# A change to a kernel

A Trainium2 kernel in raw Bass. Each change is traced through the code before it is run; then its result is given, and at the end why.

## The inputs

From the reference program:

~~~python
D_MODEL = 1024
BATCH = 1
SEQ = 512
DEPTH = 1
DEC_BATCH = 8
DEC_SEQ = 4
PAST_LEN = 4096
PAGE_SIZE = 128
N_META = 16
MIX_WIDTH = D_MODEL
GDN_WIDTH = MIX_WIDTH // 2
CONF_WIDTH = MIX_WIDTH - GDN_WIDTH
GDN_HEAD_DIM = 128
GDN_HEADS = GDN_WIDTH // GDN_HEAD_DIM
GDN_CONV = 4
GDN_CHUNK = 64
QKV_WIDTH = 3 * GDN_WIDTH
CONF_CONV = 31
IN_WIDTH = QKV_WIDTH + GDN_WIDTH + 2 * GDN_HEADS + 2 * CONF_WIDTH
N_KEYS = 128
N_EXPERTS = N_KEYS * N_KEYS
PEER_HEADS = 8
PEER_KEY_DIM = 128
PEER_TOPK = 16
PEER_BLOCK = 128
DT_MIN = 0.001
DT_MAX = 0.1
EPS = 1e-6
kernel_name = 'gdn_conformer_peer_hybrid_step'
_drawn_inputs = setup_inputs
def setup_inputs(seed: int = 0) -> dict:
    key = jax.random.key(seed)
    ks = jax.random.split(key, 24)
    f32 = jnp.float32
    def nrm(k, shape, scale):
        return scale * jax.random.normal(k, shape, f32)
    dt = jnp.exp(jax.random.uniform(ks[7], (DEPTH, GDN_HEADS), f32, math.log(DT_MIN), math.log(DT_MAX)))
    return {
        'x_prompt': nrm(ks[0], (BATCH, SEQ, D_MODEL), 1.0),
        'x_sample': nrm(ks[1], (DEC_BATCH, DEC_SEQ, D_MODEL), 1.0),
        'state_gdn': nrm(ks[2], (DEPTH, DEC_BATCH, GDN_HEADS, GDN_HEAD_DIM, GDN_HEAD_DIM), 0.05),
        'state_qkv_conv': nrm(ks[3], (DEPTH, DEC_BATCH, GDN_CONV - 1, QKV_WIDTH), 1.0),
        'state_conf_conv': nrm(ks[4], (DEPTH, DEC_BATCH, CONF_CONV - 1, CONF_WIDTH), 1.0),
        'meta_tokens': nrm(ks[5], (N_META, D_MODEL), 1.0),
        'norm_mix_w': 1.0 + nrm(ks[6], (DEPTH, D_MODEL), 0.02),
        'w_in': nrm(ks[8], (DEPTH, D_MODEL, IN_WIDTH), D_MODEL ** -0.5),
        'conv_qkv_w': nrm(ks[9], (DEPTH, GDN_CONV, QKV_WIDTH), GDN_CONV ** -0.5),
        'a_log': jnp.log(jax.random.uniform(ks[10], (DEPTH, GDN_HEADS), f32, 1.0, 16.0)),
        'dt_bias': dt + jnp.log(-jnp.expm1(-dt)),
        'gdn_norm_w': 1.0 + nrm(ks[11], (DEPTH, GDN_HEAD_DIM), 0.02),
        'conf_dw_w': nrm(ks[12], (DEPTH, CONF_CONV, CONF_WIDTH), CONF_CONV ** -0.5),
        'conf_dw_b': nrm(ks[13], (DEPTH, CONF_WIDTH), 0.02),
        'conf_ln_w': 1.0 + nrm(ks[14], (DEPTH, CONF_WIDTH), 0.02),
        'conf_ln_b': nrm(ks[15], (DEPTH, CONF_WIDTH), 0.02),
        'w_out': nrm(ks[16], (DEPTH, MIX_WIDTH, D_MODEL), MIX_WIDTH ** -0.5),
        'norm_ffn_w': 1.0 + nrm(ks[17], (DEPTH, D_MODEL), 0.02),
        'w_query': nrm(ks[18], (DEPTH, D_MODEL, PEER_HEADS * 2 * PEER_KEY_DIM), D_MODEL ** -0.5),
        'sub_keys': nrm(ks[19], (DEPTH, PEER_HEADS, 2, N_KEYS, PEER_KEY_DIM), PEER_KEY_DIM ** -0.5),
        'expert_u': nrm(ks[20], (DEPTH, N_EXPERTS, D_MODEL), D_MODEL ** -0.5),
        'expert_v': nrm(ks[21], (DEPTH, N_EXPERTS, D_MODEL), PEER_HEADS ** -0.5),
        'final_norm_w': 1.0 + nrm(ks[22], (D_MODEL,), 0.02),
    }
def setup_inputs(seed=0):
    import zlib
    import numpy as np
    out = dict(_drawn_inputs(seed))
    spreads = {}
    factors = {'gdn_norm_w': 36.311,
     'conf_ln_w': 29.482,
     'conf_ln_b': 30.477,
     'final_norm_w': 22.467,
     'norm_ffn_w': 16.386}
    for name, (base, spread) in spreads.items():
        noise = np.random.default_rng([zlib.crc32(name.encode()), seed]).standard_normal(out[name].shape)
        drawn = base * np.exp(spread * noise) if base else spread * noise
        out[name] = jnp.asarray(drawn.astype(out[name].dtype))
    for name, factor in factors.items():
        out[name] = (out[name] * factor).astype(out[name].dtype)
    return out
~~~

## The kernel

This version passes the check below. Parts that the changes do not touch are left out, as marked.

~~~python
from contextlib import ExitStack
import numpy as np
import concourse.bass as bass
from concourse import mybir
F32 = mybir.dt.float32
F32R = mybir.dt.float32r
U32 = mybir.dt.uint32
BF16 = mybir.dt.bfloat16
ALU = mybir.AluOpType
ACT = mybir.ActivationFunctionType
AX = mybir.AxisListType
P = 128
D = 1024
KT = D // P
META, SEQ, NSEQ, STEPS = 16, 512, 8, 4
TP = META + SEQ
TS = NSEQ * STEPS
NT = TP + TS
TB = 112
NTB = NT // TB
HALF = NT // 2
HEADS, DH = 4, 128
QC, CC = 4, 31
QKV, GW, CW = 1536, 512, 512
NQ, NG = QKV // P, CW // P
INW = QKV + GW + 2 * HEADS + 2 * CW
QEXT = (QC - 1) + TP
QSEG = (QC - 1) + STEPS
CEXT = (CC - 1) + TP
CSEG = (CC - 1) + STEPS
PH, KD, NK, TOPK = 8, 128, 128, 16
# ... lines 32 to 82 left out
class Steps:
    def __init__(self, sem, counts):
        self.sem, self.counts, self.n = sem, counts, 0
    def op(self, ins, *name):
        ins.then_inc(self.sem, 1)
        self.n += 1
        if name:
            self.counts[name] = self.n
        return ins
    def now(self, eng):
        if self.n:
            eng.wait_ge(self.sem, self.n)
    def wait(self, eng, *name):
        eng.wait_ge(self.sem, self.counts.get(name, 1))
def linear_blocks():
    z0, ab0 = QKV, QKV + GW
    v0 = ab0 + 2 * HEADS
    blocks = [("ab", 0, [("in", ab0, P)])]
    blocks += [("qkv", i, [("in", WB * i, WB)]) for i in range(QKV // WB)]
    glu = [("glu", c, [("in", v0 + P * c, P), ("in", v0 + CW + P * c, P)]) for c in range(NG)]
    z = [("z", i, [("in", z0 + WB * i, WB)]) for i in range(GW // WB)]
    blocks[1:1] = [glu[0]]
    blocks += [glu[1], z[0], z[1], glu[3], glu[2]]
    blocks += [("out", i, [("out", WB * i, WB)]) for i in range(D // WB)]
    blocks += [("query", i, [("query", WB * i, WB)]) for i in range(2 * PH * KD // WB)]
# ... lines 108 to 113 stand in the diff
def build(nc, ins, outs, counts):
    (x_prompt, x_sample, state_gdn, state_qkv, state_conf, meta, norm_mix_w, w_in, conv_qkv_w, a_log,
     dt_bias, gdn_norm_w, conf_dw_w, conf_dw_b, conf_ln_w, conf_ln_b, w_out, norm_ffn_w, w_query,
     sub_keys, expert_uT, expert_u, expert_v, final_norm_w) = ins
# ... lines 118 to 125 left out
    with ctx:
        def at(name, shape, dt, word):
            return nc.alloc_sbuf_tensor_at(name, shape, dt, offset=base + 4 * word)
# ... lines 129 to 131 left out
        def place(name, shape, dt=F32, region="all"):
            words = int(np.prod(shape[1:])) * mybir.dt.size(dt) // 4
            words = -(-words // 8) * 8
            t = at(name, shape, dt, used[region])
            used[region] += words
            assert used[region] <= room
            return t
# ... lines 139 to 148 left out
        seq_of = place("seq_of", [TS, NSEQ])
        ones = place("ones", [P, P])
        iota = place("iota", [P, P])
        cols = place("cols", [P, 61])
        dwcols = place("dwcols", [P, CC * NG])
# ... lines 154 to 156 left out
        xT = place("xT", [P, 2, KT, NT], F32R)
# ... lines 158 to 168 left out
        qext = place("qext", [P, 2, QEXT + NSEQ * QSEG], region="m")
        w_g = used["m"]
        used["m"] += -(-(CEXT + NSEQ * CSEG) // 8) * 8
        gext = [at(f"gext{i}", [P, CEXT + NSEQ * CSEG], F32, w)
                for i, w in enumerate((w_g, w_wrow, raws + 3 * KT * WB, raws + 3 * KT * WB + D))]
        gate = place("gate", [P, NT], region="m")
        qkvT = place("qkvT", [P, NQ, NT], region="m")
        cT = place("cT", [P, NG, NT], region="m")
        abT = at("abT", [2 * HEADS, NT], F32, used["m"] - NT)
        zT = place("zT", [P, HEADS, NT], region="m")
# ... lines 179 to 185 stand in the diff
        WQ = place("WQ", [P, HEADS, NSEQ, 2 * STEPS], region="m")
        gls = place("gls", [P, NSEQ, HEADS], region="m")
        gm = place("gm", [TS, NSEQ, HEADS], region="m")
        gdn0 = used["m"]
        used["c"] = gdn0
        crow = place("crow", [61, P], region="c")
        dwrow = place("dwrow", [CC * NG, P], region="c")
# ... lines 193 to 198 stand in the diff
            B = {}
            for name, shape in (("KH", [P, HEADS, DH]), ("KHT", [P, HEADS, P]), ("KE", [P, HEADS, DH]),
                                ("RA", [P, HEADS, 2, DH]), ("RB", [P, HEADS, 2, DH])):
                B[name] = place(f"{name}_{i}", shape, region=region)
            B["M"] = [place(f"M{m}_{i}", [P, HEADS, P], region=region) for m in range(8)]
# ... lines 204 to 207 left out
        assert used["d1"] <= w_xT + 2 * KT * NT
# ... lines 209 to 231 left out
        eqx = at("eqx", [P, 2 * PH, 2 * NT], BF16, w_xT)
# ... lines 233 to 242 left out
        SS = [at(f"SS{i}", [P, NSEQ, DH], F32, raws + KT * WB + 1024 * i) for i in range(HEADS)]
        CN = at("CN", [TB, 2, CW], F32, raws + 3 * KT * WB)
        lnst = at("lnst", [TB, NTB, 6 + 2 + 2], F32, late + 1088)
        sqb = [at(f"sqb{i}", [P, NT], F32, m0 + 512 + 1024 * i) for i in range(2)]
        RA2 = at("RA2", [P, 3 * CW], F32, raws)
        KTM = at("KTM", [TS, NSEQ * DH], F32, gdn0 + 512 * 3)
        ONB = [at(f"ONB{i}", [P, HEADS, DH], F32, raws + 3 * KT * WB + D + 512 * i) for i in range(2)]
        RA3 = at("RA3", [CC - 1 + TS, CW], F32, late + 1176 + 832)
# ... lines 251 to 275 left out
        V = Steps(sem("vector_done"), counts.setdefault("V", {}))
        A = Steps(sem("scalar_done"), counts.setdefault("A", {}))
        T = Steps(sem("tensor_done"), counts.setdefault("T", {}))
        G = Steps(sem("gpsimd_done"), counts.setdefault("G", {}))
# ... lines 280 to 303 left out
        nb = len(BLOCKS)
        first = {k: next(b for b in range(nb) if BLOCKS[b][0] == k) for k in ("ab", "out", "query")}
        raw_count = []
        for b in range(nb):
            raw_count.append(len(BLOCKS[b][2]) + (raw_count[b - 4] if b >= 4 else 0))
# ... lines 309 to 329 left out
        for n, _ in groups(0) + groups(SAMPLE):
# ... lines 331 to 340 left out
        def turn(n, ci):
            if ci >= LN:
                return LN_AT[n][0] + LN_AT[n][1] * (ci - LN), ci
            if n in ON_STEP:
                return ON_FIRST[ci] + ON_STEP[n], ci
# ... lines 346 to 361 stand in the diff
                pass
        GROUPS = sorted([(n, ci, e) for ci in range(LN) for n, e in groups(ci) if n != "sw"]
                        + [(n, LN + t, e) for t in range(NTB) for n, e in (("cs", V), ("cn", V), ("ln", A))],
                        key=lambda x: turn(x[0], x[1]))
        RING = [4, 5, 6, 7, 0, 1, 2]
        WHERE = {(n, ci): i for i, (n, ci, _) in enumerate(GROUPS)}
# ... lines 368 to 390 left out
        def unit_read(eng, u):
            b = max(b for b in range(nb) if UNIT0[b] <= u)
            (V if BLOCKS[b][0] == "out" else A).wait(eng, "unit", u)
        def rows(i, c, ci, width):
            return tok[0:c, i, ci, :].unsqueeze(2).to_broadcast([c, HEADS, width])
        def ostore(ci):
            if ci < 4:
                return qkvT[:, 2 * HEADS:3 * HEADS, CHUNKS[ci][0]:CHUNKS[ci][0] + P]
            return OS[0:CHUNKS[ci][1], ci - 4]
        SC_AB, SC_CUM, SC_QK = 2, 5, first["out"] - HEADS
        assert SET[SAMPLE] == 0
        for i in range(2):
            of_set = [ci for ci in FIRST if SET[ci] == i]
            for a, b in zip(of_set, of_set[1:]):
                assert turn("o1" if a == SAMPLE else "su", a)[0] < FIRST[b]
# ... lines 406 to 415 stand in the diff
            def load_rows(dst, s):
                sp.dma_start(dst[0:META, 0, :], meta).then_inc(s[0], 16)
                for t in range(NTB):
                    lo, hi = max(t * TB - META, 0), min((t + 1) * TB - META, SEQ)
                    r0 = META if t == 0 else 0
                    sp.dma_start(dst[r0:r0 + hi - lo, t, :], x_prompt[0, lo:hi, :]).then_inc(s[t], 16)
                sp.dma_start(dst[TB - TS:TB, NTB - 1, :], x_sample.rearrange("b s d -> (b s) d")
                             ).then_inc(s[NTB - 1], 16)
            def load_rows2(dst, s):
                sp.dma_start(dst[:, 0, :], x_prompt[0, 0:TSP, :]).then_inc(s, 16)
                sp.dma_start(dst[0:DB, 1:ND, :],
                             x_prompt[0, TSP:TSP + (ND - 1) * DB, :].rearrange("(t p) d -> p t d", p=DB)
                             ).then_inc(s, 16)
                sp.dma_start(dst[0:LASTP, ND, :], x_prompt[0, SEQ - LASTP:SEQ, :]).then_inc(s, 16)
                sp.dma_start(dst[LASTP:DB, ND, :], x_sample.rearrange("b s d -> (b s) d")).then_inc(s, 16)
# ... lines 431 to 434 left out
            def mixer_io():
                sp.dma_start(conf_sample[0][:, 0:CC - 1 - STEPS, :], state_conf[0][:, STEPS:CC - 1, :]
                             ).then_inc(out_done, 16)
                for hh in range(HEADS):
                    V.wait(sp, "low", first["out"] + hh // 2)
# ... lines 440 to 442 left out
                sp.dma_start(qkv_prompt[0, 0], RA2[0:QC - 1, 0:QKV]).then_inc(out_done, 16)
                for s in range(1, STEPS):
                    sp.dma_start(qkv_sample[0][:, s - 1, :],
                                 RA2[QC - 1 + s:QC - 1 + s + STEPS * (NSEQ - 1) + 1:STEPS, 0:QKV]
                                 ).then_inc(out_done, 16)
                sp.dma_start(conf_prompt[0, 0], RA3[0:CC - 1, :]).then_inc(out_done, 16)
                sp.dma_start(conf_sample[0][:, CC - 1 - STEPS:, :], RA3[CC - 1:, :]).then_inc(out_done, 16)
                V.wait(sp, "su", SAMPLE - 1)
                sp.dma_start(gdn_prompt[0, 0].rearrange("h k v -> k h v"), state[:]).then_inc(out_done, 16)
                sp.wait_ge(out_done, 16 * 8)
# ... lines 453 to 459 stand in the diff
                    load_rows2(h, h_in)
                    load_row(norm_ffn_w, row_in[1])
                if b == first["out"] + 3:
                    sp.dma_start(keysrow[:], sub_keys[0].rearrange("h p k d -> k (h p) d")).then_inc(keys_in, 16)
                if b in (first["out"] + 4, first["out"] + 5):
                    for hh in (2 * (b - first["out"] - 4), 2 * (b - first["out"] - 4) + 1):
# ... lines 466 to 468 left out
                    sp.wait_ge(ss_out, 32 * (b - first["out"] - 3))
                if b >= 4:
                    V.wait(sp, "low", b - 4)
                at_ = 0
                for name, c0, n in BLOCKS[b][2]:
# ... lines 474 to 476 left out
                if b == first["query"] + 5:
# ... lines 478 to 482 left out
            def load_pair(m):
                slot = (m + 1) % 4
                if m < 4:
                    V.wait(sp, "low", nb - 1 - (nb - 1 - slot) % 4)
# ... lines 487 to 490 left out
                if m < NK // 2:
                    src = expert_uT[2 * m:2 * m + 2].rearrange("k p t e -> p k (t e)")
                else:
                    src = Vw[:, 2 * m - NK:2 * m - NK + 2, :]
                sp.dma_start(RAWP[:, slot], src).then_inc(pair_in[slot], 16)
# ... lines 496 to 560 left out
        def _(pool):
            n = 0
            for dst, src in (
# ... lines 564 to 573 left out
                pool.dma_start(dst, src).then_inc(small_in, 16)
                n += 1
            assert n == 10
            def op(ins, *name):
                G.op(ins, *name)
                G.now(pool)
# ... lines 580 to 600 left out
            within(same_s[:], STEPS, 0.0, True)
            op(pool.memset(seq_of[:], 1.0))
            within(seq_of[:], STEPS, 0.0, False)
            op(pool.tensor_copy(tri_s[:], tri[0:TS, 0:TS]))
            within(tri_s[:], STEPS, 0.0, True)
            op(pool.tensor_copy(neg_s[:], neg[0:TS, 0:TS]))
            within(neg_s[:], STEPS, -BIG, True)
            op(pool.tensor_copy(pos_s[:], pos[0:TS, 0:TS]))
            within(pos_s[:], STEPS, BIG, True)
            op(pool.iota(iota[:], pattern=[[1, P]], base=0, channel_multiplier=0,
                         allow_small_or_imprecise_dtypes=True), "masks")
            T.wait(pool, "xT", 1, NTB - 1, 1)
            V.wait(pool, "xn", 1, NTB - 1)
            op(pool.memset(qext[:, :, 0:QC - 1], 0.0))
            op(pool.memset(gext[0][:, 0:CC - 1], 0.0))
# ... lines 616 to 641 stand in the diff
                    in_offset=bass.IndirectOffsetOnAxis(ap=idx[:, s_ % PAIRS:s_ % PAIRS + 1], axis=0)
                ).then_inc(rowg_in[s_ % 4], 16)
            for n in range(NK):
                pool.wait_ge(u_high, n + 1)
# ... lines 646 to 648 left out
                for s_ in GATHER_AT.get(n, ()):
# ... lines 650 to 661 left out
        def _(pe):
            mm = pe.matmul
            G.wait(pe, "ident")
            def constants():
                pe.wait_ge(small_in, 160)
                pe.transpose(bank[4][:, 0:61], crow[:], ident[0:61, 0:61])
                T.op(pe.transpose(bank[4][:, 128:128 + CC * NG], dwrow[:], ident[0:CC * NG, 0:CC * NG]), "cols")
                for c in range(NQ):
                    last = pe.transpose(bank[5][:, 24 * c:24 * c + 24], sqkv[:, P * c:P * c + P], ident[0:24, 0:24])
                T.op(last, "sqT")
                for c in range(NG):
# ... lines 673 to 675 left out
                T.op(last, "scT")
# ... lines 677 to 687 left out
            def linear(b, between=lambda n: None):
                kind, _, parts = BLOCKS[b]
                V.wait(pe, "low", b)
# ... lines 691 to 709 left out
            def scalars(b):
                if b == SC_AB:
                    unit_read(pe, UNIT0[first["ab"] + 1] - 1)
                    V.wait(pe, "scT")
# ... lines 714 to 744 left out
            V.wait(pe, "ab")
# ... lines 746 to 763 left out
            def tile(ci):
# ... lines 765 to 849 left out
                if s_:
                    for hh in range(HEADS):
# ... lines 852 to 855 left out
                        for q in range(NSEQ):
# ... lines 857 to 866 left out
                else:
# ... lines 868 to 873 left out
                    each("qs", lambda b2, i, hh: mm(b2[0:c, i * P:(i + 1) * P], qkvT[:, hh, c0:c0 + c],
# ... lines 875 to 884 left out
                                                          ident[0:c, 0:c]), c, (V, "onb"))
            def ln_tile(ci):
                t = ci - LN
                if ci == ROOTS:
# ... lines 889 to 897 stand in the diff
                                            ident[:])
                    T.op(last, n, ci)
                yield "ln"
                V.wait(pe, "cn", ci)
                free_bank("ln", ci)
                for c in range(NG):
# ... lines 904 to 906 left out
            side_by_side(tile, ln_tile)
            T.counts["mixer", "last"] = T.n
# ... lines 909 to 922 left out
            for b in range(first["out"], first["query"] - 1):
                linear(b)
                sample_state(b - first["out"] + 1)
            def last_out(n):
# ... lines 927 to 933 left out
                for t in {2: (0,), 3: (1,), 4: (2, 3, 4)}.get(n, ()):
# ... lines 935 to 937 left out
            linear(first["query"] - 1, last_out)
            unit_read(pe, UNIT0[first["query"]] - 1)
            V.wait(pe, "xlow", 2, NTP - 1, 1)
            def score(ct):
                unit_read(pe, UNIT0[first["query"]] + 2 * ct + 1)
# ... lines 943 to 948 left out
            for b in range(first["query"], nb):
                linear(b)
                i = b - first["query"]
# ... lines 952 to 1018 left out
        def _(act):
            def fn(out, in_, f, *name, **kw):
                return A.op(act.activation(out, in_, f, **kw), *name)
# ... lines 1022 to 1027 left out
            def square(k, t):
# ... lines 1029 to 1035 left out
                A.now(act)
# ... lines 1037 to 1040 left out
            def xhigh(k, t):
                c0, n = tile_rows(k, t)
                for i in range(2):
                    T.wait(act, "xT", k, t, i)
                    fn(xT[:, 0, 4 * i:4 * i + 4, c0:c0 + n],
                       norm_bank(k, t, i)[:, 0:4 * n].rearrange("p (k n) -> p k n", k=4), ACT.Copy,
                       "xhigh", k, t, i)
            def seqs(ap):
                return ap.rearrange("p (q s) -> p q s", q=NSEQ)
            def evacuate(b):
                kind, i, _ = BLOCKS[b]
                for u in range(UNIT0[b], UNIT0[b + 1]):
# ... lines 1053 to 1055 left out
                    src = bk[:, 0:HALF]
                    cols_ = slice(half * HALF, (half + 1) * HALF)
                    T.wait(act, "unit", u)
                    if kind == "ab":
                        fn(abT[:, cols_], bk[0:2 * HEADS, 0:HALF], ACT.Copy, "unit", u)
                    elif kind == "z":
                        fn(zT[:, 2 * i + m, cols_], src, ACT.Silu, "unit", u)
                    elif kind == "query":
# ... lines 1064 to 1066 left out
                        fn(qT[:, ct % 2, half * PHALF:(half + 1) * PHALF], bk[:, 0:PHALF], ACT.Copy, "unit", u)
                    elif kind == "qkv":
                        c = 2 * i + m
                        e = c % 2
                        if half == 0:
                            if c >= 2:
                                V.wait(act, "qconv", c - 2)
                            fn(qext[:, e, QC - 1:QC - 1 + HALF], src, ACT.Copy, "unit", u)
                        else:
                            k = TP - HALF
                            x = seqs(qext[:, e, QEXT:])
                            fn(qext[:, e, QC - 1 + HALF:QEXT], bk[:, 0:k], ACT.Copy)
                            fn(x[:, :, QC - 1:], seqs(bk[:, k:HALF]), ACT.Copy)
                            if c == 0:
                                V.wait(act, "sqT")
                            fn(x[:, :, 0:QC - 1], seqs(sqT[:, c, :]), ACT.Copy)
                            fn(qtail[:, c, :], bk[:, k - (QC - 1):HALF], ACT.Copy, "unit", u)
                    elif kind == "glu":
                        if n == 0 and i == 1:
                            V.wait(act, "xn", 1, NTB - 1)
                        if n == 0 and i >= 2:
                            V.wait(act, "low", first["out"] - 2)
                        k = TP - HALF
                        if n == 0:
                            fn(gext[i][:, CC - 1:CC - 1 + HALF], src, ACT.Copy, "unit", u)
                        elif n == 1:
                            x = seqs(gext[i][:, CEXT:])
                            fn(gext[i][:, CC - 1 + HALF:CEXT], bk[:, 0:k], ACT.Copy)
# ... lines 1095 to 1101 stand in the diff
                            fn(gate[:, cols_], src, ACT.Sigmoid, "unit", u)
            def silu(c):
                V.wait(act, "qconv", c)
                fn(qkvT[:, c, :], qkvT[:, c, :], ACT.Silu, "silu", c)
# ... lines 1106 to 1122 left out
            G.wait(act, "zeros")
            def scalars(b):
                if b == SC_AB:
                    V.wait(act, "ab")
                    fn(tok[:, X2], tok[:, BETA], ACT.Exp, scale=-1.0)
                    fn(tok[:, X3], tok[:, GD], ACT.Abs)
                    A.now(act)
# ... lines 1130 to 1140 left out
                if b >= SC_QK - 1 and b < SC_QK - 1 + HEADS:
                    for c in (2 * (b - SC_QK + 1), 2 * (b - SC_QK + 1) + 1):
                        if c >= 2:
                            T.wait(act, "qk2", c - 2)
                        A.now(act)
                        fn(sqb[c % 2][:], qkvT[:, c, :], ACT.Square, "qk2", c)
            done = 0
            for b in range(first["out"]):
                evacuate(b)
                while done < 2 * sum(x[0] == "qkv" for x in BLOCKS[:b]):
# ... lines 1151 to 1155 left out
            A.counts["qtail",] = A.n
# ... lines 1157 to 1160 left out
            V.wait(act, "low", first["out"] - 1)
# ... lines 1162 to 1211 left out
            def ln_tile(ci):
# ... lines 1213 to 1253 left out
            def hi_u(n):
# ... lines 1255 to 1257 left out
                act.activation(ws(n)[:, 0], raw(n), ACT.Copy).then_inc(u_high, 1)
            def hi_v(e):
# ... lines 1260 to 1265 left out
                act.activation(ws(n)[:, 0], raw(n), ACT.Copy).then_inc(v_high, 1)
# ... lines 1267 to 1308 left out
            for e in range(NK):
# ... lines 1310 to 1314 left out
                act.activation(AR[:, e % 4, 0, :], act2[:, e // 2 % 3, e % 2, :], ACT.Copy).then_inc(a_high, 1)
# ... lines 1316 to 1335 left out
        def _(dve):
            def op(ins, *name):
                return V.op(ins, *name)
            def chain(ins, *name):
                V.op(ins, *name)
                V.now(dve)
            tt = dve.tensor_tensor
            def low(b):
                n = sum(x[2] for x in BLOCKS[b][2])
                A.wait(dve, "high", b)
                op(tt(WR[:, b % 2, 1, :, 0:n], RAW[:, b % 4, :, 0:n], WR[:, b % 2, 0, :, 0:n].bitcast(F32),
                      ALU.subtract), "low", b)
            def rsqrt_in(src, dst, scale):
                chain(dve.tensor_scalar(dst, src, scale, EPS, ALU.mult, ALU.add))
            def xnorm(k, t):
                A.wait(dve, "ss", k, t)
                op(dve.tensor_scalar(ss[:, 8 + t:9 + t], ss[:, t:t + 1], 1.0 / D, EPS, ALU.mult, ALU.add), "ms", k, t)
# ... lines 1353 to 1368 left out
            def scalars(b):
                if b == SC_AB:
                    G.wait(dve, "masks")
                    T.wait(dve, "ab")
                    for ci, (c0, c) in enumerate(CHUNKS):
                        op(tt(tok[0:c, GD, ci, :], bank[4][0:c, 8 * ci:8 * ci + 4], dtb[0:c, 0:HEADS], ALU.add))
                        op(dve.tensor_copy(tok[0:c, BETA, ci, :], bank[4][0:c, 8 * ci + 4:8 * ci + 8]), "ab")
                elif b == SC_AB + 1:
                    A.wait(dve, "exps")
                    op(dve.tensor_scalar(tok[:, X2], tok[:, X2], 1.0, None, ALU.add))
                    chain(dve.tensor_scalar(tok[:, X3], tok[:, X3], 1.0, None, ALU.add), "exps")
                    op(dve.reciprocal(tok[:, BETA], tok[:, X2]))
                elif b == SC_AB + 2:
                    A.wait(dve, "ln")
                    chain(dve.scalar_tensor_tensor(tok[:, GD], tok[:, GD], 0.0, tok[:, X3], ALU.max, ALU.add))
# ... lines 1384 to 1386 left out
                    op(tt(gm[:], tok[0:TS, GD, SAMPLE, :].unsqueeze(1).to_broadcast([TS, NSEQ, HEADS]),
                          seq_of[:].unsqueeze(2).to_broadcast([TS, NSEQ, HEADS]), ALU.mult), "gm")
                elif b == SC_CUM:
                    T.wait(dve, "cum")
                    op(dve.tensor_copy(gls[:].rearrange("p b h -> p (b h)"), bank[6][:, 0:TS]))
                    for ci, (c0, c) in enumerate(CHUNKS):
                        n = c if ci == SAMPLE else P
                        op(dve.tensor_copy(tok[0:c, GC, ci, :], bank[5][0:c, 8 * ci:8 * ci + 4]))
# ... lines 1395 to 1413 stand in the diff
                if t:
                    xlow(1, t - 1)
                if t == 2:
                    low(0)
            xlow(1, NTB - 1)
            low(1)
            T.wait(dve, "cols")
            op(dve.tensor_copy(cols[:], bank[4][:, 0:61]))
            op(dve.tensor_copy(dwcols[:], bank[4][:, 128:128 + CC * NG]))
            T.wait(dve, "sqT")
            op(dve.tensor_copy(sqT[:].rearrange("p c n -> p (c n)"), bank[5][:, 0:24 * NQ]), "sqT")
            T.wait(dve, "scT")
# ... lines 1426 to 1432 stand in the diff
                    for c in (2 * i, 2 * i + 1):
# ... lines 1434 to 1449 stand in the diff
                    x = gext[c][:, CC - 1:CEXT]
                    xs = gext[c][:, CEXT:].rearrange("p (q s) -> p q s", q=NSEQ)
                    A.wait(dve, "unit", UNIT0[b] + 3)
                    op(tt(x, x, gate[:, 0:TP], ALU.mult))
                    chain(tt(xs[:, :, CC - 1:], xs[:, :, CC - 1:],
                             gate[:, TP:].rearrange("p (q s) -> p q s", q=NSEQ), ALU.mult), "glu", c)
# ... lines 1456 to 1469 stand in the diff
                op(dve.tensor_scalar(tok[0:c, RK, ci, :], bank[7][0:c, 8 * ci + 4:8 * ci + 8], EPS, None, ALU.add),
                   "qk2")
            A.wait(dve, "rqk")
# ... lines 1473 to 1479 left out
            chain(dve.tensor_copy(RA3[:], bank[7][0:CC - 1 + TS, :]), "tails")
            def tile(ci):
# ... lines 1482 to 1485 left out
                def src(n, width=c, heads=HEADS, rows_=c):
# ... lines 1487 to 1493 left out
                chain(tt(KH[0:c], src("k", P), rows(RK, c, ci, P), ALU.mult), "k", ci)
# ... lines 1495 to 1497 left out
                op(tt(RA[0:c, :, 0, :], src("v", P), rows(BETA, c, ci, P), ALU.mult), "v", ci)
                V.counts["RA", ci] = V.n
                yield "gb"
                chain(tt(sq_(M[7]), src("gb"), rows(GC, c, ci, c), ALU.subtract), "gb", ci)
                op(tt(sq_(M[6]), sq_(M[7]), mask(pos_s if s_ else pos), ALU.add))
                op(tt(sq_(M[5]), sq_(M[7]), mask(neg_s if s_ else neg), ALU.add), "arg", ci)
# ... lines 1504 to 1506 left out
                chain(tt(sq_(L), src("kk"), sq_(M[6]), ALU.mult), "kk", ci)
# ... lines 1508 to 1512 left out
                op(tt(AT[0:c, :, 0:c], src("kq"), sq_(M[5]), ALU.mult), "kq", ci)
# ... lines 1514 to 1517 left out
                op(dve.tensor_copy(sq_(M[3]), src("pt2")), "pt2", ci)
                yield "t1"
                chain(tt(sq_(M[4]), sq_(M[4]), src("t1"), ALU.add), "t1", ci)
                if not s_:
                    yield "pt4"
                    op(dve.tensor_copy(sq_(M[6]), src("pt4")), "pt4", ci)
                    yield "t2"
                    chain(tt(sq_(M[4]), sq_(M[4]), src("t2"), ALU.add), "t2", ci)
                    yield "t3"
                    chain(tt(sq_(M[4]), sq_(M[4]), src("t3"), ALU.add), "t3", ci)
                if c == P:
                    yield "nt"
                    op(dve.tensor_copy(sq_(M[1]), src("nt")), "nt", ci)
# ... lines 1531 to 1537 left out
                if c == P:
                    A.wait(dve, "r0a", ci)
                    for n, x, y, f in (("r1", RB, RA, ALU.add), ("r2", RA, RB, ALU.add), ("r3", RB, RA, ALU.subtract)):
                        for i, ab in enumerate("ab"):
                            yield n + ab
                            if i == 0:
                                V.now(dve)
                            op(tt(two(y, i), two(x, i), src(n + ab, 256, 2), f), n + ab, ci)
                    R = RA
                if s_:
                    yield "sw", HEADS - 1
                    T.wait(dve, "swh", HEADS - 1)
                    sv = gbank("sw", ci)[:, 0:256].rearrange("p (g x) -> p g x", x=2 * STEPS)
                    for i in range(2):
                        op(dve.tensor_copy(M[2][:, i, :].rearrange("p (g x) -> p g x", x=STEPS),
                                           sv[:, :, STEPS * i:STEPS * (i + 1)]), "sw", ci)
                yield "ws"
                V.now(dve)
                if c != P:
                    A.wait(dve, "r0a", ci)
                chain(tt(VN[0:c], R[0:c, :, 0, :], src("ws", P), ALU.subtract), "ws", ci)
                O = ostore(ci)
                yield "qs"
                op(tt(O, src("qs", P), rows(EQ, c, ci, P), ALU.mult), "qs", ci)
                yield "o1"
                chain(tt(M[3][0:c], src("o1", P), rows(RQ, c, ci, P), ALU.mult), "o1", ci)
                chain(tt(O, O, M[3][0:c], ALU.add))
                chain(tt(M[3][0:c], O, O, ALU.mult))
                chain(dve.tensor_reduce(tok[0:c, OSS, ci, :], M[3][0:c], AX.X, ALU.add))
                op(dve.tensor_scalar(tok[0:c, OSS, ci, :], tok[0:c, OSS, ci, :], 1.0 / DH, EPS, ALU.mult, ALU.add),
                   "oss", ci)
                if not s_:
                    yield "su"
                    chain(tt(state[:], state[:], rows(EGL, P, ci, P), ALU.mult))
                    chain(tt(state[:], state[:], src("su", P, HEADS, P), ALU.add), "su", ci)
# ... lines 1573 to 1580 left out
                op(dve.scalar_tensor_tensor(qkvT[:, 0:HEADS, c0:c0 + c], src("on", c, HEADS, P), cols[:, 60:61],
                                            zT[:, :, c0:c0 + c], ALU.mult, ALU.mult), "on", ci)
            def ln_tile(ci):
# ... lines 1584 to 1594 left out
                op(dve.tensor_scalar(lnst[:, t, 8:9], lnst[:, t, 7:8], EPS, None, ALU.add), "cvar", ci)
                yield "cn"
                T.wait(dve, "cn", ci)
                if t >= 2:
# ... lines 1599 to 1605 stand in the diff
                op(tt(KTM[:].rearrange("p (b d) -> p b d", b=NSEQ),
                      SETS[0]["KE"][0:TS, hh, :].unsqueeze(1).to_broadcast([TS, NSEQ, DH]),
                      seq_of[:].unsqueeze(2).to_broadcast([TS, NSEQ, DH]), ALU.mult), f"ktm{hh}", SAMPLE)
                dve.wait_ge(ss_in[hh], 16)
                S_ = SS[hh]
                op(tt(S_[:], S_[:], gls[:, :, hh:hh + 1].to_broadcast([P, NSEQ, DH]), ALU.mult))
                yield
                V.now(dve)
                for i in range(2):
                    T.wait(dve, f"su{hh}{i}", SAMPLE)
                    op(tt(S_[:, 4 * i:4 * i + 4], S_[:, 4 * i:4 * i + 4],
                          gbank(f"su{hh}{i}", SAMPLE)[:, :].rearrange("p (q n) -> p q n", q=4), ALU.add),
                       f"su{hh}{i}", SAMPLE)
                V.counts["ss", hh] = V.n
            chain(dve.memset(lnst[0:1, 0, 0:1], 0.0), "delta")
            state_ = sample_state(0)
            next(state_)
# ... lines 1623 to 1625 left out
            V.counts["mixlow", "last"] = V.n
            for _ in state_:
                pass
            state_ = sample_state(1)
            next(state_)
            V.counts["mixer", "last"] = V.n
            for b in range(first["out"], first["query"]):
                i = BLOCKS[b][1]
# ... lines 1634 to 1636 left out
                for t in range(NTP):
# ... lines 1638 to 1640 left out
                    op(tt(x, x, bank[(UNIT0[b] + t) % 4][0:n, 0:WB], ALU.add), "unit", UNIT0[b] + t)
                    V.counts["h2", t] = V.n
                    if b == first["query"] - 1:
# ... lines 1644 to 1647 left out
                for _ in state_:
                    pass
                if i < HEADS - 2:
                    state_ = sample_state(i + 2)
                    next(state_)
                if b < first["query"] - 1:
                    low(b + 2)
            V.counts["h2", "last"] = V.n
# ... lines 1656 to 1658 left out
            low(first["query"] + 1)
            def top(best_, besti_, v, n):
                for c in range(n):
                    op(dve.max(best_(c)[:, 0:8], v(c)))
                V.now(dve)
# ... lines 1664 to 1882 left out
def kernel(**inputs):
    from concourse import bacc
    from concourse.bass_utils import run_bass_kernel_spmd
    counts = {}
    for _ in range(2):
# ... lines 1888 to 1901 left out
~~~

## The check

Each version is built for the chip and then run in the instruction-level simulator with its race detector on. The run must end, and the outputs must be finite and agree with the reference within bounds. A version can fail by a data race, a semaphore race, a deadlock, NaN or inf, wrong values, a read of memory that it has not written, or a refusal by the build. The simulator fills memory that was never written with NaN and refuses most reads of bytes that still belong to an earlier tile.

## Change 1, to the kernel above

~~~diff
--- before.py
+++ after.py
@@ -108,6 +108,7 @@
     return blocks
 BLOCKS = linear_blocks()
 GLUS = [b for b, x in enumerate(BLOCKS) if x[0] == "glu"]
+CONV_BY = {2: 5, 3: 10, 4: 16, 5: 21, 6: 26, 7: CC, 9: CC + 12, 10: CC + 26, 11: 2 * CC + 4, 12: 2 * CC + 10}
 UNIT0 = [0]
 for _kind, _, _parts in BLOCKS:
     UNIT0.append(UNIT0[-1] + (NTP if _kind == "out" else 2 * sum(n for _, _, n in _parts) // P))
@@ -179,7 +180,6 @@
         sqT = place("sqT", [P, NQ, NSEQ * (QC - 1)], region="m")
         qtail = place("qtail", [P, NQ, (QC - 1) + TS], region="m")
         ctail = place("ctail", [P, NG, (CC - 1) + TS], region="m")
-        ctmp = place("ctmp", [P, NT], region="m")
         tok = place("tok", [P, 14, len(CHUNKS), HEADS], region="m")
         state = place("state", [P, HEADS, DH], region="m")
         dtb = place("dtb", [P, 2 * HEADS], region="m")
@@ -193,6 +193,7 @@
         sconf = place("sconf", [120, 2, CW], region="c")
         sqkv = place("sqkv", [NSEQ * (QC - 1), QKV], region="c")
         scT = place("scT", [P, NG, NSEQ * (CC - 1)], region="c")
+        taps = place("taps", [P, NSEQ * STEPS, CC], region="c")
         used["d"] = gdn0
         used["d1"] = w_xT
         def delta_set(i, region):
@@ -346,16 +347,13 @@
             late_ = HEADS - 1 if ci == SAMPLE and not isinstance(n, tuple) and STEP[n] > STEP["sw"] else 0
             return FIRST[ci] + STEP[n] + late_, ci
         def side_by_side(tile, ln_tile, filler=iter(())):
-            n = 0
             tiles = {ci: (tile if ci < LN else ln_tile)(ci) for ci in range(ROOTS + 1)}
             step = {ci: next(t, None) for ci, t in tiles.items()}
             step = {ci: n_ for ci, n_ in step.items() if n_}
             while step:
                 ci = min(step, key=lambda c: turn(step[c], c))
                 step[ci] = next(tiles[ci], None)
-                n += 1
-                if n % 3 == 0:
-                    next(filler, None)
+                next(filler, None)
                 if step[ci] is None:
                     del step[ci]
             for _ in filler:
@@ -406,10 +404,8 @@
         def mixer_out(k):
             return qkvT[:, k, :] if k < HEADS else cT[:, k - HEADS, :]
         GD, BETA, X2, X3, GC, EG, GL, EL, RQ, RK, BEG, EGL, OSS, EQ = range(14)
-        def conv_parts(dst, dstq, src, srcq, j):
-            d3 = dstq.rearrange("p (q s) -> p q s", q=NSEQ)
-            s3 = srcq.rearrange("p (q s) -> p q s", q=NSEQ)
-            return (dst, src[:, j:j + TP]), (d3, s3[:, :, j:j + STEPS])
+        def windows(seqs_, n):
+            return bass.AP(seqs_.tensor, seqs_.offset, [seqs_.ap[0], seqs_.ap[1], [1, STEPS], [1, n]])
         block = ctx.enter_context(nc.Block())
         @block.sync
         def _(sp):
@@ -453,7 +449,7 @@
             for b in range(nb):
                 if b == first["out"] + 2:
                     mixer_io()
-                    G.wait(sp, "cconv", 2)
+                    V.wait(sp, "cconv", 2)
                     V.wait(sp, "mixlow", "last")
                     T.wait(sp, "mixer", "last")
                     A.wait(sp, "mixer", "last")
@@ -616,26 +612,6 @@
             op(pool.memset(gext[1][:, 0:CC - 1], 0.0))
             op(pool.memset(tok[:], 1.0))
             op(pool.memset(state[:], 0.0), "zeros")
-            for c in (0, 2):
-                if c == 2:
-                    V.wait(pool, "low", first["out"] - 2)
-                    op(pool.memset(gext[2][:, 0:CC - 1], 0.0))
-                V.wait(pool, "glu", c)
-                for j in range(CC):
-                    w = dwcols[:, NG * j + c:NG * j + c + 1]
-                    parts = conv_parts(cT[:, c, 0:TP], cT[:, c, TP:], gext[c][:, 0:CEXT], gext[c][:, CEXT:], j)
-                    tmp = ctmp[:, 0:TP], ctmp[:, TP:].rearrange("p (q s) -> p q s", q=NSEQ)
-                    for (d, x), t_ in zip(parts, tmp):
-                        if j == 0:
-                            G.op(pool.tensor_scalar(d, x, w, cols[:, 48 + c:49 + c], ALU.mult, ALU.add))
-                        else:
-                            G.op(pool.tensor_scalar(t_, x, w, None, ALU.mult))
-                    G.now(pool)
-                    if j:
-                        for (d, x), t_ in zip(parts, tmp):
-                            G.op(pool.tensor_tensor(d, d, t_, ALU.add))
-                        G.now(pool)
-                G.counts["cconv", c] = G.n
             def gather(table, s_):
                 pool.indirect_dma_start(
                     out=rowg[:, s_ % 4, :], out_offset=None, in_=table,
@@ -889,9 +865,7 @@
                     return
                 for n in ("cs", "cn"):
                     yield n
-                    G.wait(pe, "cconv", 2)
-                    V.wait(pe, "cconv", 1)
-                    V.wait(pe, "cconv", 3)
+                    V.wait(pe, "cconv", 2)
                     free_bank(n, ci)
                     for c in range(NG):
                         last = pe.transpose(gbank(n, ci)[0:TB, c * P:(c + 1) * P], cT[:, c, t * TB:(t + 1) * TB],
@@ -1095,7 +1069,7 @@
                             fn(x[:, :, CC - 1:], seqs(bk[:, k:HALF]), ACT.Copy, "unit", u)
                             if i == 0:
                                 V.wait(act, "scT")
-                            fn(x[:, :, 0:CC - 1], seqs(scT[:, i, :]), ACT.Copy)
+                            fn(x[:, :, 0:CC - 1], seqs(scT[:, i, :]), ACT.Copy, "seqs", i)
                         else:
                             if n == 2 and b > GLUS[0]:
                                 V.wait(act, "glu", BLOCKS[max(g for g in GLUS if g < b)][1])
@@ -1395,19 +1369,37 @@
                         op(dve.tensor_copy(tok[0:n, GL, ci, :], bank[5][0:n, 8 * ci + 4:8 * ci + 8]))
                     V.now(dve)
                     op(tt(tok[:, EL], tok[:, GL], tok[:, GC], ALU.subtract), "cum")
+            def conformer_seqs(c):
+                if c == 1:
+                    T.wait(dve, "ab")
+                n = NSEQ * STEPS
+                x = gext[c][:, CEXT:].rearrange("p (q s) -> p q s", q=NSEQ)
+                w = dwcols[:, c:].rearrange("p (j g) -> p j g", g=NG) if c == 0 else \
+                    bass.AP(dwcols[:].tensor, dwcols[:, c:].offset, [dwcols[:].ap[0], [NG, CC]])
+                A.wait(dve, "seqs", c)
+                chain(tt(taps[:].rearrange("p (q s) j -> p q s j", q=NSEQ), windows(x, CC),
+                         bass.AP(w.tensor, w.offset, [w.ap[0], [0, NSEQ], [0, STEPS], [NG, CC]]), ALU.mult))
+                chain(dve.tensor_reduce(cT[:, c, TP:], taps[:], AX.X, ALU.add))
+                op(dve.tensor_scalar(cT[:, c, TP:], cT[:, c, TP:], cols[:, 48 + c:49 + c], None, ALU.add))
             def conformer_conv(c):
-                if c == NG - 1:
-                    T.wait(dve, "ab")
+                d = cT[:, c, 0:TP]
                 for j in range(CC):
                     w = dwcols[:, NG * j + c:NG * j + c + 1]
+                    x = gext[c][:, j:j + TP]
                     V.now(dve)
-                    for d, x in conv_parts(cT[:, c, 0:TP], cT[:, c, TP:], gext[c][:, 0:CEXT], gext[c][:, CEXT:], j):
-                        if j == 0:
-                            op(dve.tensor_scalar(d, x, w, cols[:, 48 + c:49 + c], ALU.mult, ALU.add))
-                        else:
-                            op(dve.scalar_tensor_tensor(d, x, w, d, ALU.mult, ALU.add))
+                    if j == 0:
+                        op(dve.tensor_scalar(d, x, w, cols[:, 48 + c:49 + c], ALU.mult, ALU.add))
+                    else:
+                        op(dve.scalar_tensor_tensor(d, x, w, d, ALU.mult, ALU.add))
                     V.counts["cconv", c] = V.n
                     yield
+            glus = [BLOCKS[b][1] for b in GLUS]
+            convs = (None for c in glus for _ in conformer_conv(c))
+            pieces = [0]
+            def conv_to(n):
+                while pieces[0] < n:
+                    next(convs)
+                    pieces[0] += 1
             op(dve.memset(ss[:], 1.0), "ss0", 1)
             for t in range(NTB):
                 xnorm(1, t)
@@ -1426,7 +1418,6 @@
             for i in range(2):
                 chain(dve.tensor_copy(scT[:, 2 * i:2 * i + 2, :].rearrange("p c n -> p (c n)"),
                                       bank[6 + i][:, 0:480]), "scT")
-            conv1 = conformer_conv(1)
             for b in range(first["out"]):
                 kind, i, _ = BLOCKS[b]
                 if kind == "qkv":
@@ -1434,16 +1425,21 @@
                         e = c % 2
                         A.wait(dve, "unit", UNIT0[b] + 2 * (c % 2) + 1)
                         G.wait(dve, "zeros")
+                        x, d = qext[:, e, :], qkvT[:, c, 0:TP]
+                        xs = qext[:, e, QEXT:].rearrange("p (q s) -> p q s", q=NSEQ)
+                        n = NSEQ * STEPS * QC
+                        tp = taps[:].rearrange("p n j -> p (n j)")[:, n * e:n * (e + 1)]
+                        op(tt(tp.rearrange("p (q s j) -> p q s j", q=NSEQ, s=STEPS), windows(xs, QC),
+                              bass.AP(cols[:].tensor, cols[:, c:].offset,
+                                      [cols[:].ap[0], [0, NSEQ], [0, STEPS], [NQ, QC]]), ALU.mult))
                         for j in range(QC):
                             w = cols[:, NQ * j + c:NQ * j + c + 1]
-                            if j:
-                                V.now(dve)
-                            for d, x in conv_parts(qkvT[:, c, 0:TP], qkvT[:, c, TP:], qext[:, e, 0:QEXT],
-                                                   qext[:, e, QEXT:], j):
-                                if j == 0:
-                                    op(dve.tensor_scalar(d, x, w, None, ALU.mult))
-                                else:
-                                    op(dve.scalar_tensor_tensor(d, x, w, d, ALU.mult, ALU.add))
+                            if j == 0:
+                                chain(dve.tensor_scalar(d, x[:, j:j + TP], w, None, ALU.mult))
+                            else:
+                                chain(dve.scalar_tensor_tensor(d, x[:, j:j + TP], w, d, ALU.mult, ALU.add))
+                        chain(dve.tensor_reduce(qkvT[:, c, TP:], tp.rearrange("p (n j) -> p n j", j=QC), AX.X,
+                                                ALU.add))
                         V.counts["qconv", c] = V.n
                 elif kind == "glu":
                     c = i
@@ -1456,14 +1452,13 @@
                     op(dve.tensor_copy(ctail[:, c, 0:CC - 1], x[:, TP - (CC - 1):]))
                     op(dve.tensor_copy(ctail[:, c, CC - 1:].rearrange("p (q s) -> p q s", q=NSEQ),
                                        xs[:, :, CC - 1:]), "ctail")
-                    if c == NG - 1:
+                    if c >= 2:
                         op(dve.memset(gext[c][:, 0:CC - 1], 0.0))
+                    conformer_seqs(c)
                 if b + 2 < nb:
                     low(b + 2)
                 scalars(b)
-                if b > GLUS[1]:
-                    for _ in range(-(-CC // (first["out"] - GLUS[1] - 1))):
-                        next(conv1, None)
+                conv_to(CONV_BY.get(b, 0))
             T.wait(dve, "qk2", 2 * HEADS - 1)
             for ci, (c0, c) in enumerate(CHUNKS):
                 op(dve.tensor_scalar(tok[0:c, RQ, ci, :], bank[7][0:c, 8 * ci:8 * ci + 4], EPS, None, ALU.add))
@@ -1599,7 +1594,7 @@
                     T.wait(dve, "ln", ci - 2)
                 op(dve.tensor_scalar(CN[:, t % 2, :], gbank("cn", ci)[0:TB, :], lnst[:, t, 6:7], lnst[:, t, 9:10],
                                      ALU.subtract, ALU.mult), "cn", ci)
-            side_by_side(tile, ln_tile, conformer_conv(3))
+            side_by_side(tile, ln_tile, convs)
             def sample_state(hh):
                 if hh:
                     T.wait(dve, f"su{hh - 1}1", SAMPLE)
~~~

### Trace

1. Diff in order.
 - `CONV_BY` is a target count of conv pieces per block.
 - `ctmp` goes from region m (-560 words); `taps` joins region c (32*31 = 992 words).
 - `side_by_side` advances `filler` every step instead of every third.
 - `conv_parts` goes and `windows` arrives (overlapping read pattern).
 - SP waits V "cconv" 2 instead of G.
 - The pool convs of channels 0 and 2, with their memset of `gext[2]`, go.
 - PE "cs"/"cn" waits only V "cconv" 2.
 - ACT names its state copy "seqs".
 - DVE gets `conformer_seqs`, a prompt-only `conformer_conv`, the generator `convs`, a rewritten qkv conv, memsets for c >= 2, and `convs` as filler.

2. Block order. WB is 256 (QKV//WB = 6 blocks). BLOCKS are ab 0, glu0 1, qkv 2..7, glu1 8, z 9 and 10, glu3 11, glu2 12, out from 13. So `GLUS` = [1, 8, 11, 12] and `glus` = [0, 1, 3, 2]. Pieces 1..31 are channel 0, 32..62 channel 1, 63..93 channel 3, 94..124 channel 2.

3. Does any piece run before its input? b=2 reaches 5 and b=7 reaches 31, all channel 0, whose glu was at b=1. b=9 reaches 43 and b=10 reaches 57, channel 1, with glu at b=8. b=11 reaches 66: four pieces of channel 3, after glu3 in that same trip. b=12 reaches 72. The other 52 run as filler. Channel 2 starts at 94, after b=12. Each piece starts with `V.now(dve)`, so the product and the previous accumulation have finished. Inputs are ready throughout.

4. Zero padding. `gext[0]` and `gext[1]` are zeroed by the pool ahead of "zeros". The first piece is at the end of b=2, and `G.wait(dve, "zeros")` stands in the qkv branch of b=2. For c = 2 and 3 the DVE memset precedes the first piece, with `V.now` between. Those two lie in RAW slot 3 (`raws + 3 * KT * WB`, plus D). Block 11 used it, and `low(11)` is issued at b=9, after `A.wait(dve, "high", b)`. Later DVE waits such as `V.now` complete it. The memset columns 0..29 are disjoint from ACT's columns from 30 on.

5. `conformer_seqs` shapes. `x` has pattern [34, 8], [1, 34]. `windows(x, 31)` gives [34, 8], [1, 4], [1, 31], largest index 3+30 = 33, the last element of a segment. Output `taps` is [124, 8], [31, 4], [1, 31]. Weights are [0, 8], [0, 4], [4, 31] from column c, largest column c+120 <= 123. Each has three free dimensions, matching the three 3-D patterns that the Trainium skill's DVE scalar operands page gives for `s3s3d3_tt`. Output s sums x[s+j]*w[j], as before, and bias column 48+c is added once. The reduction over 31 writes 32 columns.

6. Is the sequence part of `gext` complete? ACT writes new steps, then state as "seqs", c. DVE waits for unit +3 of the glu, multiplies by the gate and chains. It then waits "seqs", c. The name is recorded by `A.op` and matches. For c=0 ACT first waits V "scT", issued before the block loop, so no cycle arises.

7. qkv conv. `xs` has [7, 8], [1, 7]; windows give [7, 8], [1, 4], [1, 4], largest index 6. Weights are columns c+12j, at most 47. `tp` is 128 words at 128*e, ends at 256 <= 992. c=0 writes 0..127, c=1 writes 128..255, c=11 writes 128..255. The product is a plain `op`, but four `chain` calls follow before the reduce, so its write has landed. The next writer of a half comes after a chained reduce. "qconv" is taken after the reduce, so ACT's refill of `qext` and its silu cover all reads and writes. `A.wait(dve, "unit", ...)` at half 1 covers the state copy, which precedes the named `qtail` copy.

8. `abT` aliases `cT[:, 3]`: `used["m"] - NT` just after cT. Could a write to cT[:, 3] precede PE's reads? Its first write is `conformer_seqs(3)` at b=11. `T.wait(dve, "ab")` is met in `scalars(2)` and again in `conformer_seqs(1)` at b=8. Closed.

9. `taps` against the delta sets. Region c: 128+128+1024+1536+960 = 3776, so taps is gdn0+3776..4767, over M[0..2] of set 0 (3584..5119). The last taps read is the chained reduce at b=12. DVE's own tile writes come later. ACT's tile code is left out. Its printed wait is "low", 12, issued at b=10, which alone would not cover taps. DVE afterwards stops at `A.wait(dve, "rqk")`, whose data come from V "qk2", issued after the last taps read; ACT's matching wait lies in left-out lines. No printed ACT write to M[0..2] precedes it. Space shrinks in m, and c (4768) stays below d's words for one set, at least 7680.

10. Deadlock over "cconv" 2. PE's first "cs" waits for piece 124, which DVE must issue before its own wait on T "cs". Old code: channel 3's 31 pieces came at every third step, and PE waited for V "cconv" 3. So the first "cs" step must come after at least 93 DVE steps. The new filler needs 52 steps at one per step. 52 < 93, so all pieces precede it, and steps 1..52 need only PE work ahead of its "cs". `turn` is unchanged.

11. Do the single waits cover all channels? Channel 2 is last in `convs`, and the DVE count at its last piece lies above every piece of 0, 1 and 3 and all sequence parts. The bias add of channel 2's sequences is completed by the pieces' `V.now`. The SP wait before slot 3 is reloaded at block 15 likewise covers reads of `gext[2]` and `gext[3]`.

12. Storage reused during the filler. `ONB` covers `gext[3]` (slot 3 + 1024). Channel 3 now ends at filler call 21, where it was at step 93, so reuse is later than before. `CN` covers `gext[2]`; it is written after `T.wait(dve, "cn", ci)`, hence after "cconv" 2. `gext[1]` on the row buffer is finished by b=11, earlier than the old b=12. `RA3` lies over the gate region and is written after the last glu.

13. Pool after the removal proceeds to `pool.wait_ge(u_high, n + 1)`, so its gathers stay behind ACT's late work. No printed consumer of G "cconv" remains.

14. Weighing. No printed line shows a fault. The riskiest new access is `taps` over M[0..2] of set 0, closed on DVE by `chain(dve.tensor_reduce(cT[:, c, TP:], ...))`; the leftover doubt is in ACT's unseen tile code. Next is the filler count, closed by 52 < 93. The forecast is a pass.

Verdict before the run: it passes the check (chance of passing: 85 in 100).

### Result

The version failed with a data race.

~~~text
RaceCondition: Single-core race (core 0)
WRITE(taps_97) without proper synchronization with prior op WRITE(sqb0_162) which is Activation instruction #127, but this WRITE is only synchronized with Activation instructions through #123.
Prior Instruction I-15083 : ACT Activation wait:S[scalar_done]>=126 out=[dt.float32@sqb0_162_set:[[560, 128], [1, 560]]] in=[dt.float32@qkvT_79_set:[[6720, 128], [1, 560]], 0, 1, 0] func=ActivationFunctionType.Square  update:S[scalar_done]++1
Current Instruction I-17739 : DVE TensorTensor wait:S[scalar_done]>=121 out=[dt.float32@taps_97_set:[[992, 128], [1, 992]]] in=[dt.float32@gext1_75_set+558:[[830, 128], [34, 8], [1, 4], [1, 31]], dt.float32@dwcols_62_set+1:[[124, 128], [0, 8], [0, 4], [4, 31]]] op=AluOpType.mult  update:S[vector_done]++1
Prior Instruction Traceback:
  File
~~~

## Trying a fix

The message says that DVE's `taps` product, reading `gext1` and waiting for scalar_done 121, is ordered only through Activation #123. The earlier ACT `Square` is #127, writing `sqb0` from channel 0 of `qkvT`; the traceback is cut. Both run at block 8: `conformer_seqs(1)`, and ACT's squares, since SC_QK - 1 is 8. The new `taps` line in region c spans gdn0+3776 to 4767 and shares bytes with `sqb0` at m0 + 512; m0 is left out, likely M[0], gdn0+3584. Squares continue through block 11, so the products for channels 3 and 2 are exposed too. A repair can give `taps` storage free of `sqb`. The removed `ctmp` supplies 560 private words; half the sequences need 16*31 = 496. Waits would have to order both directions, PE's reads included.

~~~diff
--- before.py
+++ after.py
@@ -181,4 +181,5 @@
         qtail = place("qtail", [P, NQ, (QC - 1) + TS], region="m")
         ctail = place("ctail", [P, NG, (CC - 1) + TS], region="m")
+        taps = place("taps", [P, NT], region="m")
         tok = place("tok", [P, 14, len(CHUNKS), HEADS], region="m")
         state = place("state", [P, HEADS, DH], region="m")
@@ -194,5 +195,4 @@
         sqkv = place("sqkv", [NSEQ * (QC - 1), QKV], region="c")
         scT = place("scT", [P, NG, NSEQ * (CC - 1)], region="c")
-        taps = place("taps", [P, NSEQ * STEPS, CC], region="c")
         used["d"] = gdn0
         used["d1"] = w_xT
@@ -1373,12 +1373,16 @@
                 if c == 1:
                     T.wait(dve, "ab")
-                n = NSEQ * STEPS
+                nq = NSEQ // 2
+                n = nq * STEPS
                 x = gext[c][:, CEXT:].rearrange("p (q s) -> p q s", q=NSEQ)
                 w = dwcols[:, c:].rearrange("p (j g) -> p j g", g=NG) if c == 0 else \
                     bass.AP(dwcols[:].tensor, dwcols[:, c:].offset, [dwcols[:].ap[0], [NG, CC]])
                 A.wait(dve, "seqs", c)
-                chain(tt(taps[:].rearrange("p (q s) j -> p q s j", q=NSEQ), windows(x, CC),
-                         bass.AP(w.tensor, w.offset, [w.ap[0], [0, NSEQ], [0, STEPS], [NG, CC]]), ALU.mult))
-                chain(dve.tensor_reduce(cT[:, c, TP:], taps[:], AX.X, ALU.add))
+                for i in range(2):
+                    chain(tt(taps[:, 0:n * CC].rearrange("p (q s j) -> p q s j", q=nq, s=STEPS),
+                             windows(x[:, nq * i:nq * (i + 1), :], CC),
+                             bass.AP(w.tensor, w.offset, [w.ap[0], [0, nq], [0, STEPS], [NG, CC]]), ALU.mult))
+                    chain(dve.tensor_reduce(cT[:, c, TP + n * i:TP + n * (i + 1)],
+                                            taps[:, 0:n * CC].rearrange("p (n j) -> p n j", j=CC), AX.X, ALU.add))
                 op(dve.tensor_scalar(cT[:, c, TP:], cT[:, c, TP:], cols[:, 48 + c:49 + c], None, ALU.add))
             def conformer_conv(c):
@@ -1429,5 +1433,5 @@
                         xs = qext[:, e, QEXT:].rearrange("p (q s) -> p q s", q=NSEQ)
                         n = NSEQ * STEPS * QC
-                        tp = taps[:].rearrange("p n j -> p (n j)")[:, n * e:n * (e + 1)]
+                        tp = taps[:, n * e:n * (e + 1)]
                         op(tt(tp.rearrange("p (q s j) -> p q s j", q=NSEQ, s=STEPS), windows(xs, QC),
                               bass.AP(cols[:].tensor, cols[:, c:].offset,
~~~

`taps` takes exactly the 560 words of the removed `ctmp`, so region m has the size that passed, and region c ends at 3776 again. Only DVE touches `taps`. Each half uses 496 words and is reduced before the next product; the qkv convolutions use 256. The two halves write all 32 sequence columns. The main risk is another fault later in the run, hidden by this one, such as reuse during the filler. A pass is likely. Chance of passing: 84 in 100.

The patched version passed the check.

The run confirms that `taps`, placed in region m, no longer collides with ACT's squares; it was not run on a chip. The patch cures the fault: the two buffers share no words, and no wait between engines is added; the extra `chain` calls wait only on DVE's own count. It gives up one product and one reduction per channel for two of each. The value of `m0` was a guess at a left-out line and stays unproven, but the cure does not rest on it. The squares that the paragraph on the fix names do not by themselves expose channel 2: its product, at block 12, follows `A.wait(dve, "seqs", c)`, which ACT reaches in block 12, after its squares end in block 11. Whether that product could still meet PE's reads of the squares rests on left-out lines.

## Why change 1 failed

The rule is the message's, backed by the Trainium skill's architecture page: engines run in parallel and only semaphores order them. Before the change region c ended at gdn0+3776, below the squares' buffer on the likely reading of `m0`, so disjoint storage kept region c's buffers apart from the squares and no wait was needed between them. On a chip the squares that PE reads, or the products, could be overwritten; the damage is not run.

The trace in hindsight. Step 9 went wrong. It compared `taps` only with the delta sets and held that "No printed ACT write to M[0..2] precedes it". The printed alias `sqb = [at(f"sqb{i}", [P, NT], F32, m0 + 512 + 1024 * i) for i in range(2)]` was never placed.

The step assumed that tile code was ACT's only writer of those words. Listing every `at(...)` that could lie past `gdn0`, and dating its writers, would have raised the pair; the name `m0` and the order of `place` calls point at `M[0]`, though its value is not printed.

Step 14 rests on the same gap: it puts the leftover doubt in ACT's unseen tile code, while the writer that the message names is the printed `ACT.Square` in ACT's `scalars`. Step 12 words one point badly: channel 3 ends earlier than before, at filler call 21 in place of step 93, while the reuse itself does not move. The counts 52 and 93 in step 10 hold.

To carry over. When a new buffer is appended to an overlaid region, compare its word range with every alias that may lie there. For each that overlaps, check that waits (or, within one engine, an explicit drain) order every conflicting read and write of it, the same engine's included, against the new accesses, in both directions, or give the buffer words of its own.
